# A change to a kernel

A Trainium2 kernel in Tile for eight cores. Each change is traced through the code before it is run; then its result is given, and at the end why.

## The inputs

From the reference program:

~~~python
D_MODEL = 2048
BATCH = 1
SEQ = 256
DEPTH = 1
HEAD_DIM = 64
Q_CHUNK = 128
A_CONFIGS = ((128, 1), (512, 4), (2048, 16))
N_A_GROUPS = len(A_CONFIGS)
A_HEADS_PER_GROUP = 4
A_HEADS = N_A_GROUPS * A_HEADS_PER_GROUP
A_BLOCK = 128
B_HEADS = 8
MOBA_BLOCK = 256
MOBA_TOPK = 3
C_KV_HEADS = 3
C_GROUP = 4
C_HEADS = C_KV_HEADS * C_GROUP
CMP_STRIDE = 16
CMP_LEN = 2 * CMP_STRIDE
CMP_HIDDEN = 128
SLC_BLOCK = 64
SLC_TOPN = 16
WIN = 512
FORCE_SCORE = 1e9
N_HEADS = A_HEADS + B_HEADS + C_HEADS
MIX_WIDTH = N_HEADS * HEAD_DIM
A_WIDTH = 3 * A_HEADS * HEAD_DIM
B_WIDTH = 3 * B_HEADS * HEAD_DIM
C_Q_WIDTH = C_HEADS * HEAD_DIM
C_KV_WIDTH = 6 * C_KV_HEADS * HEAD_DIM
C_GATE_WIDTH = 3 * C_HEADS
IN_WIDTH = A_WIDTH + B_WIDTH + C_Q_WIDTH + C_KV_WIDTH + C_GATE_WIDTH
D_FF = 5632
CONV_WIDTH = 3
N_BUCKETS = 32
T5_MAX_DIST = 2048
EPS = 1e-6
NEG = -1e30
Q_SCALE = HEAD_DIM ** -0.5
kernel_name = "hybrid_dilated_moba_nsa_convffn"
_drawn_inputs = setup_float32
def setup_float32(seed: int = 0) -> dict:
    key = jax.random.key(0)
    ks = jax.random.split(key, 14)
    nrm = jax.random.normal
    f32 = jnp.float32
    return {
        "x": nrm(ks[0], (BATCH, SEQ, D_MODEL), f32),
        "rel_table": 0.5 * nrm(ks[1], (N_HEADS, N_BUCKETS), f32),
        "w_in": nrm(ks[2], (DEPTH, D_MODEL, IN_WIDTH), f32) * D_MODEL ** -0.5,
        "w_out": nrm(ks[3], (DEPTH, MIX_WIDTH, D_MODEL), f32) * MIX_WIDTH ** -0.5,
        "cmp_w1": nrm(ks[4], (DEPTH, 2, CMP_LEN * HEAD_DIM, CMP_HIDDEN), f32) * (CMP_LEN * HEAD_DIM) ** -0.5,
        "cmp_w2": nrm(ks[5], (DEPTH, 2, CMP_HIDDEN, HEAD_DIM), f32) * CMP_HIDDEN ** -0.5,
        "cmp_pe": 0.5 * nrm(ks[6], (DEPTH, 2, CMP_LEN, HEAD_DIM), f32),
        "norm_attn": 1.0 + 0.05 * nrm(ks[7], (DEPTH, D_MODEL), f32),
        "norm_mlp": 1.0 + 0.05 * nrm(ks[8], (DEPTH, D_MODEL), f32),
        "w_up": nrm(ks[9], (DEPTH, D_MODEL, 2 * D_FF), f32) * D_MODEL ** -0.5,
        "conv_w": nrm(ks[10], (DEPTH, CONV_WIDTH, 2 * D_FF), f32) * CONV_WIDTH ** -0.5,
        "conv_b": 0.02 * nrm(ks[11], (DEPTH, 2 * D_FF), f32),
        "w_down": nrm(ks[12], (DEPTH, D_FF, D_MODEL), f32) * D_FF ** -0.5,
        "norm_final": 1.0 + 0.05 * nrm(ks[13], (D_MODEL,), f32),
    }
def setup_float32(seed=0):
    import zlib
    import numpy as np
    out = dict(_drawn_inputs(seed))
    spreads = {}
    factors = {'norm_attn': 3.355, 'conv_b': 3.863, 'norm_mlp': 3.653}
    for name, (base, spread) in spreads.items():
        noise = np.random.default_rng([zlib.crc32(name.encode()), seed]).standard_normal(out[name].shape)
        drawn = base * np.exp(spread * noise) if base else spread * noise
        out[name] = __import__('jax').numpy.asarray(drawn.astype(out[name].dtype))
    for name, factor in factors.items():
        out[name] = (out[name] * factor).astype(out[name].dtype)
    return out
def setup_inputs():
    return {k: jnp.asarray(v).astype(jnp.bfloat16) for k, v in setup_float32(0).items()}
~~~

## The kernel

This version passes the check below. Parts that the changes do not touch are left out, as marked.

~~~python
import math
import numpy as np
from concourse import bass, mybir
from concourse.expressions import smax
F32 = mybir.dt.float32
BF = mybir.dt.bfloat16
I32 = mybir.dt.int32
AF = mybir.ActivationFunctionType
ALU = mybir.AluOpType
AX = mybir.AxisListType
GROUP = [list(range(8))]
MANUAL = {mybir.EngineType.SP, mybir.EngineType.Pool}
ALL8 = ("core_a", "core_b", "hbm")
EPS = 1e-6
NEG = -1e30
def input_shard_spec():
    return {
        "rel_table": (ALL8, None),
        "w_out": (None, None, ALL8),
        "w_down": (None, ALL8, None),
        "norm_mlp": (None, ALL8),
    }
def _bucket(d):
    n = np.maximum(d, 0)
    nf = np.maximum(n, 1).astype(np.float32)
    large = 16 + (np.log(nf / np.float32(16)) / np.float32(math.log(128.0)) * 16).astype(np.int32)
    return np.where(n < 16, n, np.minimum(large, 31))
def _consts():
    d = np.arange(384) - 127
    onehot = np.zeros((8, 33, 384), np.float32)
    bk = _bucket(d)
    for p in range(8):
        onehot[p, bk, np.arange(384)] = 1.0
        ok = d >= 0
        if p == 0:
            ok = ok & (d <= 128)
        elif p == 1:
            ok = ok & (d % 4 == 0)
        elif p == 2:
            ok = ok & (d % 16 == 0)
        onehot[p, 32] = np.where(ok, 0.0, NEG)
# ... lines 42 to 54 stand in the diff
        c = 1.0 if p >= 5 else 0.0
        a = 1.0 if p < 3 else 0.0
        flags[p] = [c, 1 - c, 0.5 * c, 0.5 * c, 0.5 * c + 1 - c, 0.5 * c, a, 1 - a]
        offs[p, 14:16] = [c, 1 - c]
        if p < 5:
            q, k, v = (768 * p, 768 * p + 256, 768 * p + 512) if p < 3 else tuple(
                b + 256 * (p - 3) for b in (2304, 2816, 3328))
            offs[p, :3] = [q, k, v]
        else:
            g = p - 5
            kv = [4608 + 192 * i + 64 * g for i in range(6)]
            offs[p, 0] = 3840 + 256 * g
            offs[p, 3:10] = [kv[2], kv[4], kv[0], kv[1], kv[3], kv[5], 5708 + 12 * g]
    m = np.arange(128)
    E = ((m[:, None, None] % 16 == m[None, None, :] // 8) & (m[None, None, :] % 8 == np.arange(8)[None, :, None])).astype(np.float32)
    import ml_dtypes
    b16 = ml_dtypes.bfloat16
    return onehot.astype(b16), bf.astype(b16), f32c, flags, offs, E.reshape(128, 1024).astype(b16)
def kernel(tc, ins, outs):
    nc = tc.nc
    onehot_np, bf_np, f32_np, flags_np, offs_np, E_np = _consts()
    onehot_d = nc.inline_tensor(onehot_np, "c_onehot")
    bf_d = nc.inline_tensor(bf_np, "c_bf")
    f32_d = nc.inline_tensor(f32_np, "c_f32")
    flags_d = nc.inline_tensor(flags_np, "c_flags")
    offs_d = nc.inline_tensor(offs_np, "c_offs")
    E_d = nc.inline_tensor(E_np, "c_E")
    out = outs[0]
    x = ins["x"]
    pid = nc.partition_id()
    sb = tc.sbuf_pool(name="sbuf", bufs=1)
    wk = tc.sbuf_pool(name="work", bufs=3)
    pp = tc.psum_pool(name="ps", bufs=6)
    po = tc.psum_pool(name="po", bufs=1)
    with sb as S, wk as W, pp as P, po as PO, tc.manual_schedule(engines=MANUAL):
        def bank():
            return P.tile([128, 512], F32, name="bank")
        def obank(i):
            return PO.tile([128, 512], F32, name="ob%d" % i)
        last = [None]
        def tc_last():
# ... lines 96 to 109 stand in the diff
        wv = S.tile([128, 16, 256], BF, name="wv")
        w1 = S.tile([128, 2, 16, 128], BF, name="w1")
        xv = x[0].rearrange("(q p) c -> p q c", p=128)
# ... lines 113 to 121 stand in the diff
            nc.scalar.dma_start(out=relT[0:32, :], in_=ins["rel_table"][:, :].rearrange("h b -> b h"))
        nc.scalar.dma_start(out=oh[:], in_=onehot_d[bass.ds(pid, 1), :, :].rearrange("a p f -> (a p) f"))
        nc.scalar.dma_start(out=cf[:], in_=f32_d[:, :])
        nc.scalar.dma_start(out=flg[:], in_=flags_d[bass.ds(pid, 1), :, :].rearrange("a p f -> (a p) f"))
        eye = cbf[:, 0:128]
# ... lines 127 to 133 stand in the diff
        p = nc.sync.partition_id()
        over = smax(p - 3, 0)
        notA, isC = (p + 5) // 8, (p + 3) // 8
        isAB = 1 - isC
        lin = p * 768 - over * 512
        o_q = off(lin + isC * 1024, 256)
        for kq in range(2):
            nc.sync.dma_start(out=wq[:, 8 * kq:8 * kq + 8, :], in_=w_in[:, 8 * kq:8 * kq + 8, bass.ds(o_q, 256)])
        o_k, o_v = off(lin + 256 + notA * 256, 256), off(lin + 512 + notA * 512, 256)
        nc.sync.dma_start(out=wkk[:], in_=w_in[:, :, bass.ds(o_k, 256)], cond=isAB)
        nc.sync.dma_start(out=wv[:], in_=w_in[:, :, bass.ds(o_v, 256)], cond=isAB)
        kvg = smax(p - 5, 0)
        kv0 = kvg * 64 + 4608
        def slot(dst, s, o):
            nc.sync.dma_start(out=dst[:, :, 64 * s:64 * s + 64], in_=w_in[:, :, bass.ds(off(o, 64), 64)], cond=isC)
        for s, i in enumerate((2, 4, 0, 1)):
            slot(wkk, s, kv0 + 192 * i)
# ... lines 151 to 183 stand in the diff
        Et = S.tile([128, 8, 128], BF, name="Et")
        SYNC = mybir.DependencyInfo(mybir.DependencyClass.Sync, mybir.DependencyReason.DATA)
        def after(dma, ins_):
            if ins_ is not None:
                tc.add_manual_dep(dma.ins, ins_.ins.name, SYNC, reason="prefetch behind the exchange")
# ... lines 189 to 195 stand in the diff
                nc.sync.dma_start(out=wd[:, 0:5, cs], in_=ins["w_down"][0, 0:640, cs].rearrange("(k p) c -> p k c", p=128))
                if nb == 0:
# ... lines 198 to 207 stand in the diff
        onesb = S.tile([128, 8], BF, name="onesb")
        mhalf = S.tile([128, 2], F32, name="mhalf")
# ... lines 210 to 226 stand in the diff
            t = S.tile([128, n], F32, name=name)
            nc.vector.tensor_copy(t[:], v[:, 0:n])
            return t
        g1 = rows_T(rows1, 16, "g1")
        pv = obank(1)
        nc.tensor.matmul(pv[0:4, 0:384], lhsT=relT[:], rhs=oh[:], start=True, stop=True)
        vec = S.tile([4, 384], BF, name="vec")
        nc.vector.tensor_copy(vec[:], pv[0:4, 0:384])
        H = S.tile([128, 4, 256], BF, name="H")
        vap = vec[:]
        for h in range(4):
            src = vec[h:h + 1, :]
            nc.scalar.dma_start(out=H[:, h, :], in_=bass.AP(src.tensor, src.offset, [list(src.ap[0]), [1, 128], [1, 256]]))
        xT = S.tile([128, 16, 256], BF, name="xT")
        ssp = S.tile([128, 2, 2], F32, name="ssp")
        jk = S.tile([128, 2, 1024], BF, name="sqjunk")
        for kb in range(4):
            pt = bank()
            v = pt[:].bitcast(BF).rearrange("p (k t) -> p k t", k=4)
            for k in range(4):
                for q in range(2):
                    nc.tensor.transpose(v[:, k, 128 * q:128 * q + 128], x_t[:, q, 128 * (4 * kb + k):128 * (4 * kb + k) + 128], eye)
            for k in range(4):
                kt = 4 * kb + k
                if k % 2:
                    nc.vector.tensor_scalar(xT[:, kt, :], v[:, k, :], g1[:, kt:kt + 1], None, op0=ALU.mult)
                else:
                    nc.scalar.activation(xT[:, kt, :], v[:, k, :], AF.Copy, scale=g1[:, kt:kt + 1])
            if kb % 2:
                hf = kb // 2
                sl = slice(1024 * hf, 1024 * hf + 1024)
                nc.scalar.activation(jk[:, 0], x_t[:, 0, sl], AF.Square, accum_out=ssp[:, 0, hf:hf + 1])
                nc.vector.tensor_tensor_reduce(jk[:, 1], x_t[:, 1, sl], x_t[:, 1, sl], 1.0, 0.0, ALU.mult, ALU.add, ssp[:, 1, hf:hf + 1])
        def rstd_of(ssq, name, n=2):
            t = S.tile([128, n], F32, name=name + "_m")
            nc.vector.tensor_scalar(t[:], ssq, 1.0 / 2048, EPS, op0=ALU.mult, op1=ALU.add)
            r = S.tile([128, n], F32, name=name)
            nc.gpsimd.tensor_tensor(r[:], t[:], mhalf[:, 0:n], op=ALU.pow)
            return r
        def bcast_rows(r, pb, name):
            for q in range(2):
                dg = W.tile([128, 128], F32, name="diagf")
                nc.vector.tensor_scalar(dg[:], eyef, r[:, q:q + 1], None, op0=ALU.mult)
                mm(pb[:, 128 * q:128 * q + 128], onesf[:], dg[:], True, True)
            t = S.tile([128, 256], F32, name=name)
            nc.scalar.activation(t[:], pb[:, 0:256], AF.Copy)
            return t
        ssq1 = S.tile([128, 2], F32, name="ssq1")
        nc.vector.tensor_tensor(ssq1[:], ssp[:, :, 0], ssp[:, :, 1], op=ALU.add)
        rstd1 = rstd_of(ssq1[:], "rstd1")
        pq = [bank(), bank()]
        for kq in range(2):
            for m in range(2):
                for kt in range(8 * kq, 8 * kq + 8):
                    mm(pq[m][:, 0:256], wq[:, kt, 128 * m:128 * m + 128], xT[:, kt, :], kt == 0, kt == 15)
        rbc1 = bcast_rows(rstd1, obank(0), "rbc1")
        for m in range(2):
            for hh in range(2):
                ps_ = slice(64 * hh, 64 * hh + 64)
# ... lines 286 to 295 stand in the diff
                mm(pb[:, 0:256], wkk[:, kt, 128 * m:128 * m + 128], xT[:, kt, :], kt == 0, kt == 15)
            return pb
        T0 = S.tile([128, 256], BF, name="T0")
        T1 = S.tile([128, 256], BF, name="T1")
        K1 = S.tile([128, 2, 256], BF, name="K1")
        K2 = S.tile([128, 256], BF, name="K2")
        T0s = S.tile([128, 256], BF, name="T0s")
        pb = projT(0)
        nc.vector.tensor_tensor(T0[:], pb[:, 0:256], rbc1[:], op=ALU.mult)
        nc.scalar.activation(T0s[0:64, :], T0[0:64, :], AF.Copy, scale=flg[0:64, 0:1])
        nc.scalar.activation(T0s[64:128, :], T0[0:64, :], AF.Copy, scale=flg[0:64, 0:1])
# ... lines 307 to 312 stand in the diff
        Pall = S.tile([128, 8, 384], BF, name="Pall")
        def phaseA(br, h):
            kk = K1[:, h // 2, :] if br == 0 else K2[:]
            sp = bank()
            mm(sp[:, 128:384], qz[:, h, 128:256], kk, True)
            mm(sp[:, 0:128], qz[:, h, 0:128], kk[:, 0:128], False)
            mm(sp[:, 0:128], H[:, h, 0:128], anti, False, True)
            mm(sp[:, 256:384], H[:, h, 0:128], anti, False)
            mm(sp[:, 128:256], H[:, h, 128:256], anti, False, True)
            nm, dn = (stats[:, 0], stats[:, 1]) if br == 0 else (st2[:, 0], st2[:, 1])
            for q, sl in ((0, slice(0, 128)), (1, slice(128, 384))):
                nc.vector.reduce_max(nm[:, q, h:h + 1], sp[:, sl], axis=AX.X, negate=True)
                nc.scalar.activation(Pall[:, 4 * br + h, sl], sp[:, sl], AF.Exp, bias=nm[:, q, h:h + 1], accum_out=dn[:, q, h:h + 1])
        ev_s = S.tile([128, 8, 16], F32, name="ev_s")
        ev1 = [S.tile([128, 8, 256], BF, name="ev1_%d" % i) for i in range(2)]
        with tc.collective(replica_groups=GROUP, shared_outs=[ev_s[:], ev1[0][:], ev1[1][:]], sems=3) as cc:
            sm = cc.sems
            phaseA(0, 0)
            phaseA(0, 1)
            phaseA(1, 0)
            phaseA(1, 1)
            pb = projT(1)
            nc.vector.tensor_tensor(T1[:], pb[:, 0:256], rbc1[:], op=ALU.mult)
            nc.vector.scalar_tensor_tensor(K1[:, 1, :], in0=T1[:], scalar=flg[:, 1:2], in1=T0s[:], op0=ALU.mult, op1=ALU.add)
            phaseA(0, 2)
            phaseA(0, 3)
            cc.remote_dma_broadcast_einops(ev_s[:], sst[:], remote_sem=sm[0], repeat="R p f -> S p R f")
            nc.vector.tensor_copy(kc2[0:64, 0, :], T1[0:64, :])
            nc.vector.tensor_copy(kc2[64:128, 0, 0:255], T1[0:64, 1:256])
            nc.vector.tensor_copy(kc2[0:64, 1, :], T1[64:128, :])
            nc.vector.tensor_copy(kc2[64:128, 1, 0:255], T1[64:128, 1:256])
            gate = S.tile([128, 2, 4, 3], F32, name="gate")
            pvb = [obank(0), obank(1)]
# ... lines 346 to 381 stand in the diff
            nc.vector.tensor_tensor(nM[:], nM[:], ev_s[:, 2, 0:8], op=ALU.min)
            za = S.tile([128, 4, 8], F32, name="za")
            nc.vector.tensor_tensor(za[:, 0:3], ev_s[:, 0:3, 0:8], nM[:].unsqueeze(1).broadcast_to([128, 3, 8]), op=ALU.subtract)
            nc.vector.tensor_tensor(za[:, 3], sst[:, 0:8], nM[:], op=ALU.subtract)
            nc.vector.tensor_scalar(za[:, 3], za[:, 3], 0.0, None, op0=ALU.max)
# ... lines 387 to 461 stand in the diff
                nc.tensor.transpose(cv[:, 128 * q:128 * q + 128], pcn[:, 4 * q:4 * q + 4, :].rearrange("p h n -> p (h n)"), eye)
            pcT = S.tile([128, 256], BF, name="pcT")
            nc.vector.tensor_copy(pcT[:], cv[:, 0:256])
            pays = [S.tile([128, 256], BF, name="pay%d" % i) for i in range(2)]
            for pr in range(2):
                o_ = bank()
                n = 0
# ... lines 469 to 486 stand in the diff
            sm = cc.sems
            ob = [bank(), bank()]
            for m in range(2):
                for q in range(2):
                    mm(ob[m][:, 128 * q:128 * q + 128], xs[:, q, 128 * m:128 * m + 128], eye, q == 0)
            for pr in range(2):
                for m in range(2):
                    for s in range(8):
                        mm(ob[m][:, 0:256], wo[:, 2 * s + pr, 128 * m:128 * m + 128], ev1[pr][:, s, :], False, s == 7 and pr == 1)
                    if pr == 0:
                        g_ins = tc_last()
# ... lines 498 to 504 stand in the diff
            sp2 = obank(0)
            for q in range(2):
                for m in range(2):
# ... lines 508 to 513 stand in the diff
            cc.wait_inc(sm[2], 16, acquire=[ev_q[:]])
        x2r = S.tile([128, 2, 256], BF, name="x2r")
        xb = obank(1)
        xbv = xb[:].bitcast(BF)[:, 0:512].rearrange("p (q f) -> p q f", q=2)
        for q in range(2):
# ... lines 519 to 535 stand in the diff
            nc.vector.tensor_reduce(ssq2[:], ev_q[:].rearrange("p s q -> p q s"), op=ALU.add, axis=AX.X)
            rb2.append(rstd_of(ssq2[:], "rstd2"))
# ... lines 538 to 544 stand in the diff
                        mm(ub_ps[b][:, 256 * j:256 * j + 256], wu_l(2 * s, b, j), ev2[0][:, s, :], j == 0 and s == 0)
# ... lines 546 to 556 stand in the diff
                for s in range(8):
                    mm(ub_ps[b][:, 256 * j:256 * j + 256], wu_l(2 * s + 1, b, j), ev2[1][:, s, :], False, s == 7)
            ub = ubs[b % 3]
            nc.vector.tensor_tensor(ub[:, 0:nj, 2:258], ub_ps[b][:].rearrange("p (j t) -> p j t", j=2)[:, 0:nj], rb2[1][:].unsqueeze(1).broadcast_to([128, nj, 256]), op=ALU.mult)
            accs = []
            for j in range(nj):
                a_ = W.tile([128, 256], BF, name="acc%d" % j)
                c = [r2T[:, i:i + 1] for i in (cw_col(j if b < 5 else 2, t, b) for t in range(4))]
                nc.scalar.activation(a_[:], ub[:, j, 2:258], AF.Identity, scale=c[0], bias=c[3])
                nc.vector.scalar_tensor_tensor(a_[:], in0=ub[:, j, 1:257], scalar=c[1], in1=a_[:], op0=ALU.mult, op1=ALU.add)
                nc.vector.scalar_tensor_tensor(a_[:], in0=ub[:, j, 0:256], scalar=c[2], in1=a_[:], op0=ALU.mult, op1=ALU.add)
                accs.append(a_)
            sg = W.tile([128, 256], BF, name="sg")
            if b < 5:
                nc.scalar.activation(sg[:], accs[1][:], AF.Silu)
                nc.gpsimd.tensor_tensor(act[:, b, :], sg[:], accs[0][:], op=ALU.mult)
            else:
                nc.scalar.activation(sg[0:64, :], accs[0][64:128, :], AF.Silu)
                nc.vector.tensor_tensor(act[0:64, 5, :], sg[0:64, :], accs[0][0:64, :], op=ALU.mult)
        rsv = S.tile([128, 2, 8, 256], BF, name="wkk")
        rsx = S.tile([128, 512], BF, name="rsx")
        ev3 = [S.tile([128, 8, 256], BF, name="ev1_%d" % q) for q in range(2)]
        oap = out[0].rearrange("(q S t) (c f) -> q (t c) S f", q=2, S=8, c=8)
        with tc.collective(replica_groups=GROUP, shared_outs=[rsv[:], rsx[:], ev3[0][:], ev3[1][:]], sems=5) as cc:
# ... lines 581 to 583 left out
            def down(q, nb, pb, k0, k1):
                for kt in range(k0, k1):
                    mm(pb[:], act[:, kt, 128 * q:128 * q + 128], wd[:, kt, 512 * nb:512 * nb + 512], kt == 0, kt == 5)
            def piece(q, nb, pb):
                yp = W.tile([128, 512], BF, name="yp")
                if nb % 2:
                    nc.vector.tensor_copy(yp[:], pb[:])
                else:
                    nc.scalar.activation(yp[:], pb[:], AF.Copy)
                cc.remote_dma_broadcast_einops(rsv[:, q, 2 * nb:2 * nb + 2, :].rearrange("p c f -> p (c f)"), yp[:], remote_sem=sm[1 + q], rearrange="R (S t) g -> S (R t) g")
            fs = {}
            def reduce(q):
                cc.wait_inc(sm[1 + q], 64, acquire=[rsv[:, q]])
                f = obank(q)
                mm(f[:, 0:256], eye, rsx[:, 256 * q:256 * q + 256], True)
                for c in range(8):
                    mm(f[:, 0:256], Et[:, c, :], rsv[:, q, c, :], False, c == 7)
                fs[q] = f
                ss3 = S.tile([128, 1], F32, name="ss3_%d" % q)
                jk3 = W.tile([128, 256], BF, name="sg")
                nc.scalar.activation(jk3[:], f[:, 0:256], AF.Square, accum_out=ss3[:])
                nc.tensor.matmul(f[:, 256:257], lhsT=blkf, rhs=ss3[:], start=True, stop=True, skip_group_check=True)
            def final(q):
# ... lines 607 to 609 left out
                nc.vector.scalar_tensor_tensor(fin[:], in0=f[:, 0:256], scalar=rstd3[:, 0:1], in1=nf[:], op0=ALU.mult, op1=ALU.mult)
                cc.remote_dma_broadcast_einops(ev3[q][:], fin[:], remote_sem=sm[3 + q], repeat="R p f -> S p R f")
            pbs = [bank() for _ in range(4)]
# ... lines 613 to 617 left out
            for nb in range(4):
                pb = bank()
                down(1, nb, pb, 0, 6)
                piece(1, nb, pb)
# ... lines 622 to 630 left out
~~~

## The check

Each version is built for the chip and then run in the instruction-level simulator with its race detector on. The run must end, and the outputs must be finite and agree with the reference within bounds. A version can fail by a data race, a semaphore race, a deadlock, NaN or inf, wrong values, a read of memory that it has not written, or a refusal by the build. The simulator fills memory that was never written with NaN and refuses most reads of bytes that still belong to an earlier tile. Tile gives a tile its slot at its first write; tiles of one tag take their slots in the order in which the code first writes them, while other ready work may be reordered; a deadlock over slots is found when the kernel is built.

## Change 1, to the kernel above

~~~diff
--- before.py
+++ after.py
@@ -42,13 +42,15 @@
         onehot[p, :32, ~ok] = 0.0
     eye = np.eye(128, dtype=np.float32)
     bf = np.concatenate([eye, eye[::-1]], 1)
-    cm = np.full((128, 2, 32), NEG, np.float32)
+    cm = np.full((128, 2, 4, 32), NEG, np.float32)
+    cm[:, :, :, 15] = -1e29
     for t in range(256):
         for n in range(15):
             if 16 * n + 31 <= t:
-                cm[t % 128, t // 128, n] = 0.0
+                cm[t % 128, t // 128, :, n] = 0.0
+    bf = np.concatenate([bf, cm.reshape(128, 256)], 1)
     blk = (np.arange(128)[:, None] // 8 == np.arange(128)[None, :] // 8).astype(np.float32)
-    f32c = np.concatenate([eye, blk, cm.reshape(128, 64)], 1)
+    f32c = np.concatenate([eye, blk], 1)
     flags = np.zeros((8, 128, 8), np.float32)
     offs = np.zeros((8, 16), np.int32)
     for p in range(8):
@@ -96,14 +98,18 @@
             return last[0]
         def mm(o_, l_, r_, st_, sp_=False):
             last[0] = nc.tensor.matmul(o_, lhsT=l_, rhs=r_, start=st_, stop=sp_, skip_group_check=True)
+        def warm(n):
+            pb = obank(0)
+            for _ in range(n):
+                nc.tensor.matmul(pb[:, 0:256], lhsT=xT[:, 0, 0:128], rhs=xT[:, 1, :], start=True, stop=True, skip_group_check=True)
         x_t = S.tile([128, 2, 2048], BF, name="x_t")
-        cbf = S.tile([128, 256], BF, name="cbf")
-        cf = S.tile([128, 320], F32, name="cf")
+        cbf = S.tile([128, 512], BF, name="cbf")
+        cf = S.tile([128, 256], F32, name="cf")
         flg = S.tile([128, 8], F32, name="flg")
         oh = S.tile([33, 384], BF, name="oh")
         relT = S.tile([33, 4], BF, name="relT")
         rows1 = S.tile([128, 128], BF, name="rows1")
-        rows2 = S.tile([128, 128], BF, name="rows2")
+        rows2 = S.tile([46, 128], BF, name="rows2")
         rowsp = S.tile([128, 128], BF, name="rowsp")
         wq = S.tile([128, 16, 256], BF, name="wq")
         wkk = S.tile([128, 16, 256], BF, name="wkk")
@@ -113,9 +119,7 @@
         nc.scalar.dma_start(out=rows1[0:16, :], in_=ins["norm_attn"][0, :].rearrange("(a b) -> a b", b=128))
         nc.scalar.dma_start(out=cbf[:], in_=bf_d[:, :])
         nc.vector.memset(relT[32:33, :], 1.0)
-        nc.vector.memset(rows2[:], 0.0)
         nc.vector.memset(wv[:, :, 192:256], 0.0)
-        nc.vector.memset(w1[:], 0.0)
         for c4 in range(4):
             nc.sync.dma_start(out=x_t[:, :, 512 * c4:512 * c4 + 512], in_=xv[:, :, 512 * c4:512 * c4 + 512])
         with nc.allow_non_contiguous_dma(reason="tiny table"):
@@ -127,7 +131,6 @@
         anti = cbf[:, 128:256]
         eyef = cf[:, 0:128]
         blkf = cf[:, 128:256]
-        cmask = cf[:, 256:320].rearrange("p (q n) -> p q n", q=2)
         w_in = ins["w_in"][0].rearrange("(k p) c -> p k c", p=128)
         def off(v, n):
             return nc.s_assert_within(v, 0, 5796 - n, skip_runtime_bounds_check_because="linear in the core index")
@@ -151,33 +154,31 @@
         slot(wv, 2, kvg * 12 + 5708)
         for i in range(2):
             for k in range(2):
-                nc.sync.dma_start(out=w1[:, i, 8 * k:8 * k + 8], in_=ins["cmp_w1"][0, i].rearrange("(i p) h -> p i h", p=128)[:, 8 * k:8 * k + 8, bass.ds(p * 0, 128)], cond=isC)
+                nc.sync.dma_start(out=w1[:, i, 8 * k:8 * k + 8], in_=ins["cmp_w1"][0, i].rearrange("(i p) h -> p i h", p=128)[:, 8 * k:8 * k + 8, :])
         slot(wv, 0, kv0 + 192 * 3)
         slot(wv, 1, kv0 + 192 * 5)
         w2 = S.tile([128, 3, 64], BF, name="w2")
         nc.gpsimd.dma_start(out=rowsp[0:32, :], in_=ins["cmp_pe"][0].rearrange("a (i l) e -> (a i) (l e)", l=2))
         for i, j in enumerate((0, 0, 1)):
             nc.gpsimd.dma_start(out=w2[:, i], in_=ins["cmp_w2"][0, j])
-        gp = pid
-        nc.gpsimd.dma_start(out=rows2[32:34, :], in_=ins["norm_mlp"][0, :].rearrange("(a b) -> a b", b=128))
+        nc.gpsimd.dma_start(out=rows2[0:2, :], in_=ins["norm_mlp"][0, :].rearrange("(a b) -> a b", b=128))
         cw, cb = ins["conv_w"], ins["conv_b"]
-        for base, off in ((34, 0), (54, 5632)):
-            for j in range(4):
-                src = cw[0, j:j + 1] if j < 3 else cb[0:1]
-                nc.gpsimd.dma_start(
-                    out=rows2[base + 5 * j:base + 5 * j + 5, :],
-                    in_=src[:, bass.ds(gp * 704 + off, 640)].rearrange("o (r c) -> (o r) c", c=128))
-            half = 0 if off == 0 else 64
-            nc.gpsimd.dma_start(out=rows2[74:77, half:half + 64], in_=cw[0, :, bass.ds(gp * 704 + off + 640, 64)])
-            nc.gpsimd.dma_start(out=rows2[77:78, half:half + 64], in_=cb[0:1, bass.ds(gp * 704 + off + 640, 64)])
-        nf = S.tile([128, 256], BF, name="nf")
-        nfs = ins["norm_final"][:]
-        nc.gpsimd.dma_start(out=nf[:], in_=bass.AP(nfs.tensor, nfs.offset, [[0, 16], [256, 8], [1, 256]]))
+        for base, off_ in ((2, 0), (22, 5632)):
+            nc.gpsimd.dma_start(out=rows2[base:base + 15, :].rearrange("(j r) c -> j r c", r=5),
+                                in_=cw[0, :, bass.ds(pid * 704 + off_, 640)].rearrange("j (r c) -> j r c", c=128))
+            nc.gpsimd.dma_start(out=rows2[base + 15:base + 20, :], in_=cb[0, bass.ds(pid * 704 + off_, 640)].rearrange("(r c) -> r c", c=128))
+            half = 0 if off_ == 0 else 64
+            nc.gpsimd.dma_start(out=rows2[42:45, half:half + 64], in_=cw[0, :, bass.ds(pid * 704 + off_ + 640, 64)])
+            nc.gpsimd.dma_start(out=rows2[45:46, half:half + 64], in_=cb[0:1, bass.ds(pid * 704 + off_ + 640, 64)])
         wo = S.tile([128, 16, 256], BF, name="wo")
         nc.sync.dma_start(out=wo[:], in_=ins["w_out"][0].rearrange("(k p) c -> p k c", p=128))
         xs = S.tile([128, 2, 256], BF, name="xs")
         nc.sync.dma_start(out=xs[:], in_=x[0, :, bass.ds(pid * 256, 256)].rearrange("(q p) c -> p q c", p=128))
-        wu = S.tile([128, 16, 1408], BF, name="wu")
+        nf = S.tile([128, 256], BF, name="nf")
+        nfs = ins["norm_final"][:]
+        nc.sync.dma_start(out=nf[:], in_=bass.AP(nfs.tensor, nfs.offset, [[0, 16], [256, 8], [1, 256]]))
+        wu = S.tile([128, 16, 1280], BF, name="wu")
+        wmix = S.tile([128, 16, 2, 64], BF, name="wmix")
         w_up = ins["w_up"][0].rearrange("(s m p) c -> p m s c", p=128, m=2)
         wuv = wu[:].rearrange("p (s m) c -> p m s c", m=2)
         wd = S.tile([128, 6, 2048], BF, name="wd")
@@ -189,7 +190,9 @@
         def load_wu(n, gate_=None):
             m, sg, j = n // 8, n % 8 // 2, n % 2
             ss = slice(2 * sg, 2 * sg + 2)
-            after(nc.sync.dma_start(out=wuv[:, m, ss, 704 * j:704 * j + 704], in_=w_up[:, m, ss, bass.ds(pid * 704 + 5632 * j, 704)]), gate_)
+            after(nc.sync.dma_start(out=wuv[:, m, ss, 640 * j:640 * j + 640], in_=w_up[:, m, ss, bass.ds(pid * 704 + 5632 * j, 640)]), gate_)
+        def load_mix(j):
+            nc.sync.dma_start(out=wmix[:, :, j, :], in_=ins["w_up"][0].rearrange("(k p) c -> p k c", p=128)[:, :, bass.ds(pid * 704 + 5632 * j + 640, 64)])
         def load_wd():
             for nb in range(4):
                 cs = slice(512 * nb, 512 * nb + 512)
@@ -198,10 +201,12 @@
                     nc.sync.dma_start(out=wd[0:64, 5, :], in_=ins["w_down"][0, 640:704])
             nc.sync.dma_start(out=Et[:], in_=E_d[:, :].rearrange("p (c m) -> p c m", c=8))
         qz = S.tile([128, 4, 256], BF, name="qz")
-        vz = [[S.tile([128, 4, 128], BF, name="vz%d%d" % (br, st)) for st in range(2)] for br in range(2)]
+        vz1 = [S.tile([128, 4, 128], BF, name="vz1%d" % st) for st in range(2)]
+        vz2 = [S.tile([128, 2, 128], BF, name="vz2%d" % st) for st in range(2)]
+        gv4 = S.tile([128, 4, 32], BF, name="gv4")
+        gk = S.tile([128, 32], BF, name="gk")
         kc2 = S.tile([128, 2, 256], BF, name="kc2")
         vcb = S.tile([128, 2, 128], BF, name="vcb")
-        gh = S.tile([128, 2, 32], BF, name="gh")
         act = S.tile([128, 6, 256], BF, name="act")
         ubs = [S.tile([128, 2, 258], BF, name="ub%d" % i) for i in range(3)]
         onesf = S.tile([128, 128], F32, name="onesf")
@@ -210,17 +215,13 @@
         nc.vector.memset(onesf[:], 1.0)
         nc.vector.memset(mhalf[:], -0.5)
         nc.vector.memset(qz[:], 0.0)
-        for r_ in vz:
-            for t_ in r_:
+        def late_memsets():
+            for t_ in (kc2, vcb, gv4, gk, vz1[0], vz1[1], vz2[0], vz2[1]):
                 nc.vector.memset(t_[:], 0.0)
-        nc.vector.memset(onesb[:], 1.0)
-        nc.vector.memset(kc2[:], 0.0)
-        nc.vector.memset(vcb[:], 0.0)
-        nc.vector.memset(gh[:], 0.0)
-        nc.vector.memset(act[64:128, 5, :], 0.0)
-        for u in ubs:
-            nc.vector.memset(u[:, :, 0:2], 0.0)
-        nc.gpsimd.memset(wd[64:128, 5, :], 0.0)
+            nc.vector.memset(onesb[:], 1.0)
+            nc.vector.memset(act[64:128, 5, :], 0.0)
+            for u in ubs:
+                nc.vector.memset(u[:, :, 0:2], 0.0)
         def rows_T(rows, n, name, bk=None):
             v = (bk or obank(0))[:].bitcast(BF)[:, 0:128]
             nc.tensor.transpose(v[:, 0:n], rows[0:n, :], eye[0:n, 0:n])
@@ -286,10 +287,6 @@
                 nc.vector.scalar_tensor_tensor(qz[ps_, 2 * m + hh, :], in0=pq[m][ps_, 0:256], scalar=0.125, in1=rbc1[ps_, :], op0=ALU.mult, op1=ALU.mult)
         hr1 = S.tile([128, 2], F32, name="hr1")
         nc.gpsimd.tensor_scalar(hr1[:], rstd1[:], 0.5, None, op0=ALU.mult)
-        rn1 = S.tile([128, 2], F32, name="rn1")
-        nc.gpsimd.tensor_scalar(rn1[:], rstd1[:], flg[:, 1:2], None, op0=ALU.mult)
-        rs1 = S.tile([128, 2], F32, name="rs1")
-        nc.gpsimd.tensor_scalar(rs1[:], rstd1[:], flg[:, 0:1], None, op0=ALU.mult)
         def projT(m):
             pb = bank()
             for kt in range(16):
@@ -307,6 +304,7 @@
         nc.vector.scalar_tensor_tensor(K1[:, 0, :], in0=T0[:], scalar=flg[:, 1:2], in1=T0s[:], op0=ALU.mult, op1=ALU.add)
         nc.vector.tensor_copy(K2[0:64, :], T0[64:128, :])
         nc.vector.tensor_copy(K2[64:128, :], T0[64:128, :])
+        late_memsets()
         sst = S.tile([128, 16], F32, name="sst")
         stats = sst[:].rearrange("p (s q h) -> p s q h", s=2, q=2)
         st2 = S.tile([128, 2, 2, 4], F32, name="st2")
@@ -346,36 +344,77 @@
             for st in range(2):
                 for kt in range(16):
                     mm(pvb[st][:, 128:256], xT[:, kt, 128 * st:128 * st + 128], wv[:, kt, 128:256], kt == 0, kt == 15)
-            phaseA(1, 2)
-            phaseA(1, 3)
+            V4 = [S.tile([128, 256], BF, name="V4%d" % st) for st in range(2)]
             for st in range(2):
                 th = W.tile([128, 12], F32, name="th")
                 nc.scalar.activation(th[:], pvb[st][:, 180:192], AF.Tanh, scale=hr1[:, st:st + 1])
                 nc.vector.scalar_tensor_tensor(
                     gate[:, st], in0=th[:].rearrange("p (h b) -> p h b", h=4), scalar=flg[:, 2:3],
                     in1=flg[:, 3:6].unsqueeze(1).broadcast_to([128, 4, 3]), op0=ALU.mult, op1=ALU.add)
+            phaseA(1, 2)
+            phaseA(1, 3)
             r2a = rows_T(rowsp, 32, "r2a", bank())
             kcp = S.tile([128, 2, 16, 16], BF, name="kcp")
             for i in range(2):
                 base = kc2[:, i, :]
                 src = bass.AP(base.tensor, base.offset, [list(base.ap[0]), [2, 16], [16, 15]])
                 nc.vector.tensor_tensor(kcp[:, i, :, 0:15], src, r2a[:, 16 * i:16 * i + 16].unsqueeze(2).broadcast_to([128, 16, 15]), op=ALU.add)
-            gdb = S.tile([128, 2, 2, 4], F32, name="gdb")
-            nc.vector.reciprocal(gdb[:, 1], st2[:, 1])
-            nc.vector.tensor_tensor(gdb[:, 1], gdb[:, 1], gate[:, :, :, 2], op=ALU.mult)
+            gdb = [S.tile([128, 2, 4], F32, name="gdb%d" % i) for i in range(2)]
+            nc.vector.reciprocal(gdb[1][:], st2[:, 1])
+            nc.vector.tensor_tensor(gdb[1][:], gdb[1][:], gate[:, :, :, 2], op=ALU.mult)
             PTall = S.tile([128, 2, 2048], BF, name="x_t")[:].rearrange("p a b -> p (a b)")[:, 0:3072].rearrange("p (u c) -> p u c", u=8)
-            def phaseB1(br, h):
+            def phaseB1(br, h, eng):
                 D = W.tile([128, 2, 128], BF, name="D")
                 for q in range(2):
-                    nc.vector.tensor_scalar(D[:, q], eye, gdb[:, br, q, h:h + 1], None, op0=ALU.mult)
+                    (nc.gpsimd if br == 1 and q else nc.vector).tensor_scalar(D[:, q], eye, gdb[br][:, q, h:h + 1], None, op0=ALU.mult)
                 tp = bank()
                 for b in range(3):
                     mm(tp[:, 128 * b:128 * b + 128], Pall[:, 4 * br + h, 128 * b:128 * b + 128], D[:, min(b, 1)], b == 0, True)
-                if h % 2:
+                if eng == 0:
                     return nc.vector.tensor_copy(PTall[:, 4 * br + h], tp[:, 0:384])
                 return nc.scalar.activation(PTall[:, 4 * br + h], tp[:, 0:384], AF.Copy)
+            hp = bank()
+            for i in range(2):
+                for j in range(16):
+                    mm(hp[:, 16 * i:16 * i + 15], w1[:, i, j, :], kcp[:, i, j, 0:15], j == 0, j == 15)
+            hv = hp[:, 0:32].rearrange("p (i n) -> p i n", i=2)[:, :, 0:15]
+            hsq = S.tile([128, 2, 15], F32, name="hsq")
+            nc.scalar.activation(hsq[:], hv, AF.Square)
+            nc.vector.tensor_scalar(hsq[:], hsq[:], 0.044715, 1.0, op0=ALU.mult, op1=ALU.add)
+            nc.vector.tensor_tensor(hsq[:], hv, hsq[:], op=ALU.mult)
+            hth = S.tile([128, 2, 15], F32, name="hth")
+            nc.scalar.activation(hth[:], hsq[:], AF.Tanh, scale=0.7978845608028654)
+            nc.vector.scalar_tensor_tensor(gk[:, 0:15], in0=hth[:, 0], scalar=1.0, in1=hv[:, 0], op0=ALU.add, op1=ALU.mult)
+            nc.vector.scalar_tensor_tensor(gv4[:, :, 0:15], in0=hth[:, 1].unsqueeze(1).broadcast_to([128, 4, 15]), scalar=1.0,
+                                           in1=hv[:, 1].unsqueeze(1).broadcast_to([128, 4, 15]), op0=ALU.add, op1=ALU.mult)
+            kp = bank()
+            mm(kp[:, 0:32], w2[:, 0:2, :].rearrange("p a e -> p (a e)"), gk[:], True, True)
+            mm(kp[:, 64:128], gv4[:].rearrange("p a e -> p (a e)"), w2[:, 2, :], True, True)
+            kc = S.tile([128, 32], BF, name="kc")
+            nc.vector.tensor_scalar(kc[:], kp[:, 0:32], 0.5, None, op0=ALU.mult)
+            sc = bank()
+            mm(sc[:, 0:256], eye, cbf[:, 256:512], True)
+            for q in range(2):
+                for h in range(4):
+                    o_ = 128 * q + 32 * h
+                    mm(sc[:, o_:o_ + 32], qz[:, h, 128 * q:128 * q + 128], kc[:], False, True)
             for h in range(4):
-                phaseB1(1, h)
+                nc.scalar.activation(vcb[32 * h:32 * h + 32, h // 2, 64 * (h % 2):64 * (h % 2) + 64], kp[32 * h:32 * h + 32, 64:128], AF.Copy, scale=0.5)
+            scv = sc[:, 0:256].rearrange("p (g n) -> p g n", n=32)
+            mc = S.tile([128, 8], F32, name="mc")
+            nc.vector.tensor_reduce(mc[:], scv, op=ALU.max, axis=AX.X)
+            pc = S.tile([128, 8, 32], F32, name="pc")
+            nc.vector.tensor_tensor(pc[:], scv, mc[:].unsqueeze(2).broadcast_to([128, 8, 32]), op=ALU.subtract)
+            nc.scalar.activation(pc[:], pc[:], AF.Exp)
+            dc = S.tile([128, 8], F32, name="dc")
+            nc.vector.tensor_reduce(dc[:], pc[:], op=ALU.add, axis=AX.X)
+            nc.vector.reciprocal(dc[:], dc[:])
+            dcv = dc[:].rearrange("p (q h) -> p q h", q=2)
+            nc.vector.tensor_tensor(dcv, dcv, gate[:, :, :, 0], op=ALU.mult)
+            pcn = S.tile([128, 8, 32], BF, name="pcn")
+            nc.vector.tensor_tensor(pcn[:], pc[:], dc[:].unsqueeze(2).broadcast_to([128, 8, 32]), op=ALU.mult)
+            for h in range(4):
+                phaseB1(1, h, 1)
             cc.wait_inc(sm[0], 16, acquire=[ev_s[:]])
             nM = S.tile([128, 8], F32, name="nM")
             nc.vector.tensor_tensor(nM[:], ev_s[:, 0, 0:8], ev_s[:, 1, 0:8], op=ALU.min)
@@ -387,75 +426,29 @@
             nc.scalar.activation(za[:], za[:], AF.Exp, scale=-1.0)
             nc.vector.tensor_tensor(za[:, 0:3], za[:, 0:3], ev_s[:, 0:3, 8:16], op=ALU.mult)
             zs = S.tile([128, 8], F32, name="zs")
-            nc.vector.tensor_tensor(zs[:], za[:, 0], za[:, 1], op=ALU.add)
-            nc.vector.tensor_tensor(zs[:], zs[:], za[:, 2], op=ALU.add)
+            nc.vector.tensor_reduce(zs[:], za[:, 0:3].rearrange("p g n -> p n g"), op=ALU.add, axis=AX.X)
             nc.vector.reciprocal(zs[:], zs[:])
             nc.vector.scalar_tensor_tensor(za[:, 3], in0=za[:, 3], scalar=flg[:, 6:7], in1=zs[:], op0=ALU.mult, op1=ALU.mult)
-            nc.vector.reciprocal(gdb[:, 0], stats[:, 1])
-            nc.vector.scalar_tensor_tensor(gdb[:, 0], in0=gdb[:, 0], scalar=flg[:, 7:8], in1=gate[:, :, :, 1], op0=ALU.mult, op1=ALU.mult)
-            nc.vector.tensor_tensor(gdb[:, 0], gdb[:, 0], za[:, 3].rearrange("p (q h) -> p q h", q=2), op=ALU.add)
+            nc.vector.reciprocal(gdb[0][:], stats[:, 1])
+            nc.vector.scalar_tensor_tensor(gdb[0][:], in0=gdb[0][:], scalar=flg[:, 7:8], in1=gate[:, :, :, 1], op0=ALU.mult, op1=ALU.mult)
+            nc.vector.tensor_tensor(gdb[0][:], gdb[0][:], za[:, 3].rearrange("p (q h) -> p q h", q=2), op=ALU.add)
             for h in range(4):
-                g_ins = phaseB1(0, h)
+                g_ins = phaseB1(0, h, h % 2)
                 load_wu(h, g_ins if h % 2 == 0 else None)
-            hp = bank()
-            for i in range(2):
-                for j in range(16):
-                    mm(hp[:, 16 * i:16 * i + 15], w1[:, i, j, :], kcp[:, i, j, 0:15], j == 0, j == 15)
-            hs = S.tile([128, 2, 15], F32, name="hs")
-            hv = hp[:, 0:32].rearrange("p (i n) -> p i n", i=2)[:, :, 0:15]
-            nc.vector.tensor_copy(hs[:], hv)
-            hsq = S.tile([128, 2, 15], F32, name="hsq")
-            nc.vector.tensor_tensor(hsq[:], hs[:], hs[:], op=ALU.mult)
-            nc.vector.tensor_scalar(hsq[:], hsq[:], 0.044715, 1.0, op0=ALU.mult, op1=ALU.add)
-            nc.vector.tensor_tensor(hsq[:], hsq[:], hs[:], op=ALU.mult)
-            hth = S.tile([128, 2, 15], F32, name="hth")
-            nc.scalar.activation(hth[:], hsq[:], AF.Tanh, scale=0.7978845608028654)
-            nc.vector.tensor_scalar(hth[:], hth[:], 0.5, 0.5, op0=ALU.mult, op1=ALU.add)
-            nc.vector.tensor_tensor(gh[:, :, 0:15], hth[:], hs[:], op=ALU.mult)
-            gv4 = S.tile([128, 4, 32], BF, name="gv4")
-            nc.vector.tensor_copy(gv4[:], gh[:, 1, :].unsqueeze(1).broadcast_to([128, 4, 32]))
-            kp = bank()
-            mm(kp[:, 0:32], w2[:, 0:2, :].rearrange("p a e -> p (a e)"), gh[:, 0, :], True, True)
-            mm(kp[:, 64:128], gv4[:].rearrange("p a e -> p (a e)"), w2[:, 2, :], True, True)
-            kc = S.tile([128, 32], BF, name="kc")
-            nc.vector.tensor_copy(kc[:], kp[:, 0:32])
-            for h in range(4):
-                nc.scalar.activation(vcb[32 * h:32 * h + 32, h // 2, 64 * (h % 2):64 * (h % 2) + 64], kp[32 * h:32 * h + 32, 64:128], AF.Copy)
-            sc = bank()
-            for q in range(2):
-                for h in range(4):
-                    o_ = 128 * q + 32 * h
-                    mm(sc[:, o_:o_ + 32], qz[:, h, 128 * q:128 * q + 128], kc[:], True, True)
             for st in range(2):
                 for kt in range(16):
                     mm(pvb[st][:, 0:128], xT[:, kt, 128 * st:128 * st + 128], wv[:, kt, 0:128], kt == 0, kt == 15)
-            scs = S.tile([128, 2, 4, 32], F32, name="scs")
-            scv = sc[:, 0:256].rearrange("p (q h n) -> p q h n", q=2, h=4)
-            for q in range(2):
-                nc.vector.tensor_tensor(scs[:, q], scv[:, q], cmask[:, q].unsqueeze(1).broadcast_to([128, 4, 32]), op=ALU.add)
-            mc = S.tile([128, 8], F32, name="mc")
-            scf = scs[:].rearrange("p q h n -> p (q h) n")
-            nc.vector.tensor_reduce(mc[:], scf, op=ALU.max, axis=AX.X)
-            nc.vector.tensor_scalar(mc[:], mc[:], -1e29, None, op0=ALU.max)
-            nc.vector.tensor_tensor(scf, scf, mc[:].unsqueeze(2).broadcast_to([128, 8, 32]), op=ALU.subtract)
-            pc = S.tile([128, 8, 32], F32, name="pc")
-            nc.scalar.activation(pc[:], scf, AF.Exp)
-            dc = S.tile([128, 8], F32, name="dc")
-            nc.vector.tensor_reduce(dc[:], pc[:], op=ALU.add, axis=AX.X)
-            nc.vector.tensor_scalar(dc[:], dc[:], 1e-30, None, op0=ALU.max)
-            nc.vector.reciprocal(dc[:], dc[:])
-            dcv = dc[:].rearrange("p (q h) -> p q h", q=2)
-            nc.vector.tensor_tensor(dcv, dcv, gate[:, :, :, 0], op=ALU.mult)
-            pcn = S.tile([128, 8, 32], BF, name="pcn")
-            nc.vector.tensor_tensor(pcn[:], pc[:], dc[:].unsqueeze(2).broadcast_to([128, 8, 32]), op=ALU.mult)
-            for st in range(2):
-                pb = pvb[st]
+                nc.scalar.activation(V4[st][:], pvb[st][:, 0:256], AF.Copy, scale=rstd1[:, st:st + 1])
                 v0 = W.tile([128, 64], BF, name="v0")
-                nc.scalar.activation(v0[:], pb[:, 0:64], AF.Copy, scale=rs1[:, st:st + 1])
-                for h in range(4):
-                    c = 64 * (h % 2)
-                    nc.vector.scalar_tensor_tensor(vz[0][st][:, h, c:c + 64], in0=pb[:, 64 * h:64 * h + 64], scalar=rn1[:, st:st + 1], in1=v0[:], op0=ALU.mult, op1=ALU.add)
-                    nc.scalar.activation(vz[1][st][:, h, c:c + 64], pb[:, 64:128], AF.Copy, scale=rstd1[:, st:st + 1])
+                nc.vector.tensor_scalar(v0[:], V4[st][:, 0:64], flg[:, 0:1], None, op0=ALU.mult)
+                for par in range(2):
+                    o1 = vz1[st][:, par, 64 * par:64 * par + 64]
+                    nc.vector.scalar_tensor_tensor(bass.AP(o1.tensor, o1.offset, [list(o1.ap[0]), [256, 2], [1, 64]]),
+                                                   in0=V4[st][:].rearrange("p (a b e) -> p b a e", a=2, b=2)[:, par], scalar=flg[:, 1:2],
+                                                   in1=v0[:].unsqueeze(1).broadcast_to([128, 2, 64]), op0=ALU.mult, op1=ALU.add)
+                o2 = vz2[st][:, 0, :]
+                nc.gpsimd.tensor_copy(bass.AP(o2.tensor, o2.offset, [list(o2.ap[0]), [192, 2], [1, 64]]),
+                                      V4[st][:, 64:128].unsqueeze(1).broadcast_to([128, 2, 64]))
             ct = bank()
             cv = ct[:].bitcast(BF)
             for q in range(2):
@@ -469,18 +462,19 @@
                 for h in (2 * pr, 2 * pr + 1):
                     for br in (1, 0):
                         u = 4 * br + h
-                        mm(o_[:, 0:256], vz[br][0][:, h, :], PTall[:, u, 0:256], n == 0)
-                        mm(o_[:, 128:256], vz[br][1][:, h, :], PTall[:, u, 256:384], False)
+                        vzz = [vz2[st][:, h % 2, :] if br else vz1[st][:, h, :] for st in range(2)]
+                        mm(o_[:, 0:256], vzz[0], PTall[:, u, 0:256], n == 0)
+                        mm(o_[:, 128:256], vzz[1], PTall[:, u, 256:384], False)
                         n += 1
                 mm(o_[:, 0:256], vcb[:, pr, :], pcT[:], False, True)
                 nc.scalar.activation(pays[pr][:], o_[:, 0:256], AF.Copy)
                 cc.remote_dma_broadcast_einops(ev1[pr][:], pays[pr][:], remote_sem=sm[1 + pr], repeat="R p f -> S p R f")
-            w_ag1 = []
+            warm(24)
             for pr in range(2):
                 cc.wait_inc(sm[1 + pr], 16, acquire=[ev1[pr][:]])
         ev2 = [S.tile([128, 8, 256], BF, name="ev2_%d" % i) for i in range(2)]
         ev_q = S.tile([128, 8, 2], F32, name="ev_q")
-        r2T = rows_T(rows2, 78, "r2T")
+        r2T = rows_T(rows2, 46, "r2T")
         x2T = S.tile([128, 2, 256], BF, name="x2T")
         sq2 = S.tile([128, 2, 256], BF, name="sq2")
         with tc.collective(replica_groups=GROUP, shared_outs=[ev_q[:], ev2[0][:], ev2[1][:]], sems=3) as cc:
@@ -498,7 +492,7 @@
                         load_wu(4 + m, g_ins)
             for m in range(2):
                 p2 = S.tile([128, 256], BF, name="p2_%d" % m)
-                nc.vector.tensor_scalar(p2[:], ob[m][:, 0:256], r2T[:, 32 + m:33 + m], None, op0=ALU.mult)
+                nc.vector.tensor_scalar(p2[:], ob[m][:, 0:256], r2T[:, m:m + 1], None, op0=ALU.mult)
                 cc.remote_dma_broadcast_einops(ev2[m][:], p2[:], remote_sem=sm[m], repeat="R p f -> S p R f")
                 nc.scalar.activation(sq2[:, m], ob[m][:, 0:256], AF.Square)
                 nc.vector.tensor_copy(x2T[:, m], ob[m][:, 0:256])
@@ -508,6 +502,7 @@
                     mm(sp2[:, 8 * q:8 * q + 8], sq2[:, m, 128 * q:128 * q + 128], onesb[:], m == 0, m == 1)
             pq2 = S.tile([128, 2], F32, name="pq2")
             nc.vector.tensor_copy(pq2[:], sp2[:, 0:16].rearrange("p (q o) -> p q o", q=2)[:, :, 0])
+            warm(22)
             cc.remote_dma_broadcast_einops(ev_q[:], pq2[:], remote_sem=sm[2], repeat="R p f -> S p R f")
             cc.wait_inc(sm[0], 16, acquire=[ev2[0][:]])
             cc.wait_inc(sm[1], 16, acquire=[ev2[1][:]])
@@ -519,17 +514,12 @@
             for m in range(2):
                 nc.tensor.transpose(xbv[:, q, 128 * m:128 * m + 128], x2T[:, m, 128 * q:128 * q + 128], eye)
         nc.scalar.activation(x2r[:], xbv, AF.Copy)
-        cw_col = lambda kind, j, i: (34 + 5 * j + i) if kind == 0 else ((54 + 5 * j + i) if kind == 1 else 74 + j)
+        nc.gpsimd.memset(wd[64:128, 5, :], 0.0)
+        cw_col = lambda kind, j, i: (2 + 5 * j + i) if kind == 0 else ((22 + 5 * j + i) if kind == 1 else 42 + j)
         def wu_l(kt, b, j):
             if b == 5:
                 return wmix[:, kt, :, :].rearrange("p j c -> p (j c)")
-            return wu[:, kt, 704 * j + 128 * b:704 * j + 128 * b + 128]
-        wmix = S.tile([128, 2, 1024], BF, name="sqjunk")[:].rearrange("p a (k j c) -> p (a k) j c", j=2, c=64)
-        wmv = wmix.rearrange("p (s m) j c -> p m j s c", m=2)
-        def mix_copy(m, sg):
-            ss = slice(2 * sg, 2 * sg + 2)
-            for j in range(2):
-                nc.scalar.activation(wmv[:, m, j, ss], wuv[:, m, ss, 704 * j + 640:704 * j + 704], AF.Copy)
+            return wu[:, kt, 640 * j + 128 * b:640 * j + 128 * b + 128]
         rb2 = []
         def rstd2_bc():
             ssq2 = S.tile([128, 2], F32, name="ssq2")
@@ -538,7 +528,6 @@
             rb2.append(bcast_rows(rb2[0], obank(0), "rbc2"))
         ub_ps = [bank() for _ in range(6)]
         for sg in range(4):
-            mix_copy(0, sg)
             for b in range(6):
                 for j in range(2 if b < 5 else 1):
                     for s in (2 * sg, 2 * sg + 1):
@@ -546,11 +535,12 @@
                 if sg == 0 and b == 0:
                     for n in range(6, 16):
                         load_wu(n, tc_last() if n == 6 else None)
+                        if n == 6:
+                            load_mix(0)
+                            load_mix(1)
                     load_wd()
                 if sg == 0 and b == 2:
                     rstd2_bc()
-        for sg in range(4):
-            mix_copy(1, sg)
         for b in range(6):
             nj = 2 if b < 5 else 1
             for j in range(nj):
~~~

### Trace

1. The hunks in order.
- Constants: `cm` becomes [128,2,4,32] with column 15 at -1e29, and moves into `cbf` (512 wide). `cf` shrinks to 256.
- `warm(n)` writes tag `ob0` and reads `xT`.
- `rows2` becomes [46,128], and its memset and that of `w1` go. `w1` loads on every core.
- `rows2` DMAs are merged and renumbered. `nf` moves to SP.
- `wu` becomes 1280 wide, with a new `wmix` loaded by `load_mix`.
- `vz` becomes `vz1`/`vz2`, and `gh` becomes `gk`/`gv4`. The memsets move into `late_memsets`, and the `wd` memset moves far down on Pool.
- `rn1` and `rs1` go. `gdb` is split in two.
- The compressed branch moves ahead of `wait_inc(sm[0])`, with the mask added by a matmul.
- V goes through `V4`. `warm(24)` and `warm(22)` are added. `r2T` columns are renumbered, and `mix_copy` goes.

2. Are all 46 rows of `rows2` written before `rows_T(rows2, 46, "r2T")`? Rows 0:2 hold norm_mlp. Base 2 writes 2..16 from conv_w and 17..21 from conv_b. Base 22 writes 22..36 and 37..41. Rows 42:45 and 45:46 are written in halves 0:64 and 64:128. No row is missing. `cw_col`: kind 0, t=3, b=4 gives 2+15+4=21; kind 1 gives 41; mix gives 42..45. The norm columns `r2T[:, m:m+1]` are 0 and 1. The numbering agrees.

3. How does the merged DMA address SBUF? `rows2[base:base+15, :].rearrange("(j r) c -> j r c", r=5)` gives [5 rows,3],[1 row,5],[1,128]. The second dim steps whole partitions. The Trainium skill, page "DMA: Bandwidth & Descriptors", warns that such an SBUF-side pattern builds and runs but mis-addresses, since the partition comes from dim 0 alone; a destination walked through a shape register is exempt. Read that way, rows 2, 7 and 12 would land and rows 3..6 would stay unwritten. Against it, this split is not a permutation: 5 rows times 5 is the outer step, so the two dims fold exactly to [row,15],[1,128], and the logical order is plain row order. The page's example, "(k p) f -> p k f", cannot fold. Whether the pattern is folded before lowering is not in the printed lines, so this place stays open as the main risk.

4. Does the mask survive the move? `cm.reshape(128, 256)` orders q,h,n, and scores use `o_ = 128 * q + 32 * h`, the same columns. `mm(sc[:, 0:256], eye, cbf[:, 256:512], True)` overwrites and sets the bits of 256 columns; the eight later matmuls have start False and add. For t=0, column 15 is -1e29 and the others about -1e30: the max is -1e29, exp gives 1 at column 15 and 0 elsewhere, so `dc`=1 and there is no division by zero. Column 15 then meets `vcb` row 15, which comes from `gv4[..., 15]`=0, so it adds nothing. For t=255, column 15 underflows to 0. Products 0 times -1e30 in the identity matmul are zero, so no NaN arises.

5. Is the gelu the same? `gk` = (tanh+1)*h, and the 0.5 is applied in `kc` and in the `vcb` activation's `scale=0.5`. `hsq` is (0.044715 h²+1)·h. Each VectorE instruction has one PSUM tensor input (`hv`) and one SBUF input, so the two-PSUM-input rule is not met. `gk[:, 15:32]` and `gv4` tails come from `late_memsets()`, which precedes their writes.

6. On cores 0..4 `w1` was zero and is now real. Does that leak? `kc2` holds finite projections there, the exp argument is at most 0, and `dc` is at least 1. `gate` component 0 is `0.5*c` times tanh plus `0.5*c`, which is 0 for c=0. `pcn` is zero, so nothing leaks.

7. The V path. `pvb[st][:, 0:128]` starts a new group in the bank that holds columns 128:256. The start clears bits, not data, per the Trainium skill's PSUM page, so `V4` reads both halves correctly. `vz1`: for par=1, offset 1*128+64=192 and step 256 reach heads 1 and 3 at columns 64:128; `in0` `[:, par]` gives heads par and par+2. `vz2`: offsets 0 and 192 reach slot 0 columns 0:64 and slot 1 columns 64:128, read as `h % 2`. The GpSimd copy reads `V4` in SBUF, not PSUM. On C cores `flg[:, 1:2]`=0 multiplies finite V. The other three quarters of each tile are zeroed beforehand.

8. `phaseB1` puts `D[:, 1]` on GpSimd for br 1. Its operands `eye` and `gdb[1]` are both in SBUF, so it is legal. `D` has three slots; h=3 needs h=0's three matmuls, which depend on no later Pool work. `hp`, `kp`, `sc` and then four `tp` use tag `bank` with six slots. `hp` is freed by `gv4`, `kp` by `vcb`, `sc` by the `pc` subtract; none of those waits for a later bank. No cycle over slots shows.

9. `ob0` order: `pvb[0]`, warm(24), `r2T`'s transpose, `sp2`, warm(22), `rbc2`. Does warm overwrite a live bank? Its first write waits for the `V4` and `th` readers of `pvb[0]`; warm(22) follows the `pq2` copy, the last reader of `sp2`. `warm` writes columns that nobody reads, and `xT` is fully written by then.

10. `wmix`: `load_mix` writes `wmix[:, :, j, :]` with k = 2s+m, and `wu_l` reads `wmix[:, kt]` with kt = 2s or 2s+1. The two calls come in code at sg=0, b=0, ahead of the first b=5 read in sg=0. The `wu` slices 640*j+128*b end at 640+512+128=1280, in bounds. Byte counts: `wu` 40960 + `wmix` 4096 = 45056, the old `wu` alone; `sqjunk` stays. `vz` loses 1024, `V4` adds 1024, `cbf`/`cf` add 256, `scs` loses 1024. There is no net growth.

11. Moved memsets. `wd[64:128, 5, :]` is zeroed on Pool before `load_wd` and `down`, on rows that no DMA writes. `act[64:128, 5, :]`, `ubs` and `onesb` are set in the first phase, before their readers. `kc2[64:128, :, 255]` is zeroed before the copies leave it. `w1` is now wholly loaded: k=0,1 cover 16 blocks for both i. `nf` moves to SP with no cast, which HWDGE allows.

12. The removed `sqjunk` reuse and the `rn1`/`rs1` removals leave no reader: `wmv` and `mix_copy` are gone too. `V4` rounds V to bf16 before the flag product of 0 or 1, a negligible loss.

13. Weighing: values, slots, space and ordering close. The one open place, and the riskiest new access, is the merged conv_w destination of step 3. It is certain to cover rows 2..16 and 22..36 in logical order, and would leave unwritten rows only if the two partition dims are not folded; what closes it is that 5 rows times 5 equals the outer step, in `"(j r) c -> j r c", r=5`. The forecast is a pass, with unwritten `rows2` data as the alternative.

Verdict before the run: it passes the check (chance of passing: 69 in 100).

### Result

The version read memory that it had not written, or went out of bounds.

~~~text
concourse.bass_interp.WorkerFailure: Worker process crashed during simulation: 1 (exit code 1), 2 (exit code 1), 3 (exit code 1), 4 (exit code 1), 5 (exit code 1), 6 (exit code 1), 7 (exit code 1), 8 (exit code 1)
Worker 1 raised ValueError: rows2_122: access pattern [[640, 3], [1, 640]] at element offset 256, with 2-byte elements, spans bytes [0, 1280) of each partition, counted from the tensor's first byte there, but the tensor's bytes there are [0, 256). On trn2 a run past the end does not wrap into the next partition: it lands on whatever is allocated after the tensor in the same one. Keep the access inside the tensor, or allocate one tensor that covers the whole range
(The other workers' errors are in this exception's `raised`, and on stderr.)
~~~

## Trying a fix

Step 3 left this destination open. `rows2_122` at offset 256 is row 2 of 128 elements; `[[640, 3], [1, 640]]` is `j` beside `r` and `c` merged, 1280 bytes against a 256-byte row. The row dims were not folded, so each `j` needs its own 5-row DMA, for both bases.

~~~diff
--- before.py
+++ after.py
@@ -165,6 +165,6 @@
         cw, cb = ins["conv_w"], ins["conv_b"]
         for base, off_ in ((2, 0), (22, 5632)):
-            nc.gpsimd.dma_start(out=rows2[base:base + 15, :].rearrange("(j r) c -> j r c", r=5),
-                                in_=cw[0, :, bass.ds(pid * 704 + off_, 640)].rearrange("j (r c) -> j r c", c=128))
+            for j in range(3):
+                nc.gpsimd.dma_start(out=rows2[base + 5 * j:base + 5 * j + 5, :], in_=cw[0, j, bass.ds(pid * 704 + off_, 640)].rearrange("(r c) -> r c", c=128))
             nc.gpsimd.dma_start(out=rows2[base + 15:base + 20, :], in_=cb[0, bass.ds(pid * 704 + off_, 640)].rearrange("(r c) -> r c", c=128))
             half = 0 if off_ == 0 else 64
~~~

Each destination is now five whole rows stepped by dim 0, so none runs past its 256 bytes, and rows 2..16 and 22..36 keep the order that `cw_col` expects. Four more Pool DMAs are issued in all and no space is added. The source form matches the neighbouring `cb` load. The remaining risk is a later fault in the large change that the early crash hid; the trace found none. Chance of passing: 82 in 100.

The patched version passed the check.

The run confirms that one DMA per `j`, each to five whole rows, removes the overrun, and that nothing it had hidden fails the check. It does not test the two bases apart, and the patched version was not run on a chip. The patch cures the fault. It gives up the merging of the three conv_w loads of each base, which costs four more DMAs. No other printed place has the slip.

## Why change 1 failed

The rule that decides the case is on the Trainium skill's page "DMA: Bandwidth & Descriptors", and the message reports its effect: an SBUF operand takes its partition from dim 0 only, and later steps run on inside the same partition. The row step equals the length of the inner run, so the last two dims merge into one run, while the two row dims stay apart. Before the change each 640-wide conv_w load wrote five rows of `rows2` for one `j`, so dim 0 alone stepped the rows.

By the DMA page, a chip would be harmed (not run). Rows 2, 7 and 12 would each get their own 128 elements and spill 512 more into neighbouring SBUF bytes; rows 3 to 6, 8 to 11 and 13 to 16 would miss theirs. The page exempts only a destination walked through a shape register; this pattern prints as constants.

The trace in hindsight. Step 3 found the right line and cited the right warning, then argued against it before leaving the place open: it claimed the dims "fold exactly to [row,15],[1,128]". It tested only the outer pair. The inner pair folds too, and that is the fold the message shows. Nothing printed showed the outer fold taking place. The page's `(k p) f -> p k f` was set aside because it cannot fold, but the rule names any non-leading dim that steps partitions.

The arithmetic "5 rows times 5" is also wrong: the outer step is one row times 5, 128·5 = 640. Step 2 closed "No row is missing" on logical row order, which rested on the same assumption.

Step 13 repeated the slip, called the place both open and closed by that product, and forecast a pass. Setting 640 elements against the 128 per partition would have shown the overrun.

Two smaller slips did not bear on the result. Step 7's "other three quarters of each tile" is wrong: the writes fill 256 of the 512 elements per partition of each `vz1` tile and 128 of the 256 of each `vz2` tile, so the memsets supply the other half. Step 5's "Each VectorE instruction has one PSUM tensor input" passes over the `tensor_scalar` on `hsq`, which reads SBUF alone.

To carry over. When a DMA's SBUF side has its partition dim split in a rearrange, write out the [step, count] list. If any dim after the first steps whole rows, take it as running past the row's end inside one partition, even where the logical order is unchanged; only a destination walked through a DGE shape register is exempt.
